# A change to a kernel

A Trainium2 kernel in raw Bass. Each change is traced through the code before it is run; then its result is given, and at the end why.

## The inputs

From the reference program:

~~~python
D_MODEL = 1024
BATCH = 1
SEQ = 256
DEPTH = 1
GRID_W = 64
CTX_LEN = 256
EPS = 1e-6
MLSTM_HEADS = 4
MLSTM_DH = 128
MLSTM_W = MLSTM_HEADS * MLSTM_DH
MLSTM_GATES = 2 * 2 * MLSTM_HEADS
MLSTM_CHUNK = 128
ATTN_Q_HEADS = 8
ATTN_KV_HEADS = 2
ATTN_GROUP = ATTN_Q_HEADS // ATTN_KV_HEADS
ATTN_DH = 64
ATTN_Q_W = ATTN_Q_HEADS * ATTN_DH
ATTN_KV_W = ATTN_KV_HEADS * ATTN_DH
WINDOW = 128
ATTN_BLOCK = 128
ROPE_BASE = 10000.0
ROPE_AXIS_FREQS = ATTN_DH // 4
N_BRANCH = 2
IN_SIZES = (MLSTM_W, MLSTM_W, MLSTM_W, MLSTM_W, MLSTM_GATES,
            ATTN_Q_W, ATTN_KV_W, ATTN_KV_W, N_BRANCH * D_MODEL)
D_IN = 4 * MLSTM_W + MLSTM_GATES + ATTN_Q_W + 2 * ATTN_KV_W + N_BRANCH * D_MODEL
PEER_HEADS = 8
PEER_N_KEYS = 128
PEER_N_EXPERTS = PEER_N_KEYS * PEER_N_KEYS
PEER_KEY_DIM = 256
PEER_HALF = PEER_KEY_DIM // 2
PEER_TOPK = 16
PEER_BLOCK = 128
D_MIX = D_MODEL
D_FOURIER = D_MIX // 4
FOURIER_GROUPS = 4
D_FG = D_FOURIER // FOURIER_GROUPS
HEAD_DIM = 64
CONV_WIDTH = 3
def setup_inputs(seed=0):
    out = dict(first_inputs(seed))
    for name, value in second_inputs(seed + 1).items():
        if name != "x":
            out[name + "_2"] = value
    return out
def setup_inputs(seed=0):
    import zlib
    import numpy as np
    out = dict(_drawn_inputs(seed))
    spreads = {}
    factors = {'mlstm_norm_g': 3.467,
     'attn_q_norm_g': 8.0,
     'attn_k_norm_g': 8.0,
     'attn_sink': 8.0,
     'norm1_2': 3.029,
     'norm2_2': 3.413,
     'rpb_2': 8.0,
     'b_rg_2': 64.0,
     'b_re_2': 8.0}
    for name, (base, spread) in spreads.items():
        noise = np.random.default_rng([zlib.crc32(name.encode()), seed]).standard_normal(out[name].shape)
        drawn = base * np.exp(spread * noise) if base else spread * noise
        out[name] = __import__('jax').numpy.asarray(drawn.astype(out[name].dtype))
    for name, factor in factors.items():
        out[name] = (out[name] * factor).astype(out[name].dtype)
    return out
~~~

## The kernel

This version passes the check below. Parts that the changes do not touch are left out, as marked.

~~~python
from contextlib import ExitStack
import numpy as np
import concourse.bass as bass
from concourse import mybir
F32 = mybir.dt.float32
F32R = mybir.dt.float32r
U32 = mybir.dt.uint32
ALU = mybir.AluOpType
ACT = mybir.ActivationFunctionType
X = mybir.AxisListType.X
P = 128
D = 1024
KD = D // P
T = 256
NT = T // P
# ... lines 16 to 19 left out
SLOTS = 4
HEADS = 4
# ... lines 22 to 25 left out
UNITS = NT * AH
RH = 8
TOPK = 16
NKEY = 128
PICKS = RH * TOPK
UNITS_P = NT * RH
SLOTS_P = NT * PICKS
ROWS_IN = 7
# ... lines 34 to 39 left out
QUADS = NE // QUAD
MAX_ROUNDS = T // ROOM
OUT_PARTS = 4
Q_SLABS = 12
# ... lines 44 to 58 stand in the diff
N_SLABS = S_MOE + QUADS * Q_SLABS
CONSTS = {}
_n = 0
for _name, _w in (("ident", P), ("ones", P), ("tri0", P), ("tri1", P), ("seen0", P), ("seen1", P),
                  ("window", NT * T), ("near", DH), ("cos", NT * 32), ("sin", NT * 32), ("iota", P),
                  ("dft_c", NT * T), ("dft_s", NT * T), ("dch_c", P), ("dch_s", P), ("pairs", 2)):
# ... lines 65 to 79 left out
    _n += _w
N_ROW = _n
# ... lines 82 to 90 stand in the diff
        def sb(name, n, dt=F32):
            return ctx.enter_context(nc.sbuf_tensor(name, [P, n], dt))
# ... lines 93 to 95 left out
        big = sb("big", 20080)
        scratch = sb("scratch", 4096)
        xT = sb("xT", KD * T)
        hT = sb("hT", KD * T)
        hcT = sb("hcT", KD * T)
# ... lines 101 to 110 left out
        ps = ctx.enter_context(nc.psum_tensor("ps", [P, 8 * 512], F32))
        def bank(b, n=512, at=0):
            return ps[:, b * 512 + at:b * 512 + at + n]
# ... lines 114 to 122 left out
        def at(t, o, n):
            return t[:, o:o + n]
# ... lines 125 to 136 left out
        gat = at(big, 7184, 64)
        aqN = at(big, 7248, 1024)
        akN = at(big, 8272, 512)
        avN = at(big, 8784, 512)
# ... lines 141 to 151 left out
        probsT = [at(big, 19052, 512), at(big, 19564, 512), at(hcT, 1536, 512)]
        decay = hcT
        logit = [at(hT, 0, 512), at(hT, 512, 512), at(hcT, 512, 512)]
        probs = [at(hT, 1024, 512), at(hT, 1536, 512), at(hcT, 1024, 512)]
        aN = at(big, 0, 1024)
        mT = at(big, 1024, 1024)
        aT = at(big, 2048, 1024)
# ... lines 159 to 167 stand in the diff
        dots = at(big, 16896, SLOTS_P)
        acts = at(big, 17152, SLOTS_P)
        wsel = at(big, 17408, SLOTS_P)
        diag = [at(big, 17664 + i * P, P) for i in range(DIAGS)]
        top1 = at(big, 18176, 2 * TOPK)
        idx1 = at(big, 18208, 2 * TOPK)
        idx1f = at(big, 18240, 2 * TOPK)
        top2 = at(big, 18272, TOPK)
        pos = at(big, 18288, TOPK)
        posab = at(big, 18304, 2 * TOPK)
# ... lines 178 to 185 stand in the diff
        fN = at(big, 5120, 512)
        hcv = at(big, 5632, 512)
# ... lines 188 to 197 left out
        xN = at(big, 0, NT * D)
# ... lines 199 to 211 left out
        i8 = at(big, M0 + 56, 8).bitcast(U32)
# ... lines 213 to 239 left out
        mod_filled = sem("mod_filled")
        mod_stored = sem("mod_stored")
# ... lines 242 to 247 left out
        bank_filled = sem("bank_filled")
        bank_emptied = sem("bank_emptied")
# ... lines 250 to 275 left out
        turn_stored = sem("turn_stored")
# ... lines 277 to 292 left out
        rscores_filled = sem("rscores_filled")
        rscores_stored = sem("rscores_stored")
# ... lines 295 to 298 left out
        rows_loaded = [sem(f"rows_loaded{i}") for i in range(ROWS_IN)]
# ... lines 300 to 330 left out
        dve_step = sem("dve_step")
        act_step = sem("act_step")
# ... lines 333 to 339 stand in the diff
            return (4, 5, 6, 1, 2, 7, 2)[i]
# ... lines 341 to 349 stand in the diff
            def load(n, slot, value):
                if value is not None:
# ... lines 352 to 355 left out
            for dst, src in ((xT, x_t), (hcT, ctx_t), (col, cols), (row, rows), (cst, consts)):
# ... lines 357 to 379 left out
        def _(pool):
            for s in range(SLOTS_P):
# ... lines 382 to 389 stand in the diff
                    out=uv[b], out_offset=None, in_=peer_uv,
                    in_offset=bass.IndirectOffsetOnAxis(ap=idxu[:, s:s + 1], axis=0)).then_inc(rows_loaded[b], 16)
        @block.scalar
        def _(act):
            steps = [0]
            def step(ins):
                steps[0] += 1
                ins.then_inc(act_step, 1)
# ... lines 398 to 400 left out
            def ada_row(n, buf, b=6):
                act.wait_ge(adarow_filled, n + 1)
                nc.scalar.activation(buf, bank(b), ACT.Copy).then_inc(adarow_stored, 1)
            for n in range(ADA_FIRST):
                ada_row(n, big[:, 0:512])
# ... lines 406 to 413 left out
            unit = [0]
            def empty(dst, func=ACT.Copy, scale=1.0, src=None):
                u = unit[0]
                unit[0] += 1
                act.wait_ge(bank_filled, u + 1)
                b = unit_bank(u)
                nc.scalar.activation(dst, bank(b) if src is None else src(b), func,
# ... lines 421 to 440 stand in the diff
            step(nc.scalar.activation(soft, soft, ACT.Exp, scale=-1.0))
            nc.scalar.activation(soft, soft, ACT.Ln, bias=1.0).then_inc(soft_ready, 1)
            for c in range(2):
                act.wait_ge(kT_filled, c + 1)
                nc.scalar.activation(
                    kTl.rearrange("p (h t) -> p h t", h=HEADS)[:, :, c * P:(c + 1) * P],
                    bank(6 + c).rearrange("p (h t) -> p h t", h=HEADS), ACT.Copy).then_inc(kT_stored, 1)
            for c in range(2):
                empty(aqN[:, c * 512:(c + 1) * 512])
            for c in range(2):
                empty(sigO[:, c * 512:(c + 1) * 512], ACT.Sigmoid)
            def merge_gates(c):
                empty(sigG[:, c * 512:(c + 1) * 512], ACT.Sigmoid)
# ... lines 454 to 460 left out
            for n in range(4):
# ... lines 462 to 466 left out
                nc.scalar.activation(pair[n % 2], bank(1 + n % 2), ACT.Copy).then_inc(smatT_stored, 1)
# ... lines 468 to 473 left out
            def turned(n, dst):
                act.wait_ge(turn_filled, n + 1)
                nc.scalar.activation(dst, bank(turn_bank(n)), ACT.Copy).then_inc(turn_stored, 1)
# ... lines 477 to 480 left out
            def attention(blk):
# ... lines 482 to 492 left out
                def store_turned(u):
# ... lines 494 to 496 left out
                    nc.scalar.activation(probsT[u % 3], bank(2 + u % 2), ACT.Copy).then_inc(probsT_stored, 1)
                first = blk * UNITS
                softmax(first)
                for u in range(first, first + UNITS):
                    if u + 1 < first + UNITS:
# ... lines 502 to 508 stand in the diff
            for n in range(2):
                turned(6 + n, aT[:, n * 512:(n + 1) * 512])
# ... lines 511 to 529 stand in the diff
                g = gsel[:, n * TOPK:(n + 1) * TOPK]
                nc.scalar.activation(g, g, ACT.Exp, accum_out=zsum[:, n:n + 1]).then_inc(texp_ready, 1)
            def weigh(s):
                c = slice(s, s + 1)
                act.wait_ge(dot_ready, s + 1)
                step(nc.scalar.activation(acts[:, c], dots[:, c], ACT.Gelu_apprx_tanh))
                step(nc.scalar.activation(wsel[:, c], acts[:, c], ACT.Copy, scale=gsel[:, c]))
                if s >= DIAGS:
                    act.wait_ge(slot_summed, s - DIAGS + 1)
                nc.scalar.activation(diag[s % DIAGS], ident, ACT.Copy, scale=wsel[:, c]).then_inc(diag_made, 1)
# ... lines 540 to 550 stand in the diff
            norm(3, hcT, lambda k: modc(1, 0, k, 1))
            norm(4, hT, lambda k: modc(1, 0, k, 0))
            for c in range(4):
                empty(kT2[:, c * 512:(c + 1) * 512])
            for c in range(4):
                empty(vN2[:, c * 512:(c + 1) * 512])
            for c in range(2):
                empty(qT2[:, c * 512:(c + 1) * 512])
            empty(fN)
            empty(hcv)
            for c in range(2):
                empty(gbc[:, c * 512:(c + 1) * 512])
            for n, dst in enumerate((tCS[:, 0:512], tCS[:, 512:1024], foT, catT[:, 0:512])):
                act.wait_ge(four_filled, n + 1)
                nc.scalar.activation(dst, bank(n % 2), ACT.Copy).then_inc(four_stored, 1)
# ... lines 566 to 568 left out
            norm(5, hT, lambda k: modc(1, 3, k, 0))
            for t in range(NT):
# ... lines 571 to 579 left out
            with act.Fori(0, n_rounds) as r:
                with act.Fori(0, QUADS) as q:
# ... lines 582 to 585 left out
                    nc.scalar.activation(xg[:, 512:1024], bank(0), ACT.Copy).then_inc(xg_high, 1)
# ... lines 587 to 589 left out
                    nc.scalar.activation(ye[:, 512:1024], bank(1), ACT.Copy).then_inc(ye_high, 1)
# ... lines 591 to 597 left out
        def _(pe):
            def weights(n, i=None):
                v = 16 * (n // SLOTS + 1)
                pe.wait_ge(slab_loaded[n % SLOTS], v if i is None else i * 16 + v)
                return slab[n % SLOTS]
# ... lines 603 to 605 left out
            def mm(*a, signal=None, **kw):
                ins = nc.tensor.matmul(*a, **kw)
                if signal is not None:
                    ins.then_inc(signal, 1)
                elif spent[0]:
                    ins.then_inc(slab_used, 1)
                    spent[0] = False
            def slab_done():
                assert not spent[0]
                spent[0] = True
            def chain(dst, pairs, signal=None):
                for k, (a, b) in enumerate(pairs):
                    last = k == len(pairs) - 1
                    mm(dst, a, b, start=k == 0, stop=last, signal=signal if last else None)
            pe.wait_ge(cond_ready, 1)
            cnd = conds.rearrange("p (k m c) -> p k m c", k=KD, m=2)
            def ada_rows(w, m, b=6):
                w = w.rearrange("p (k n) -> p k n", k=KD)
                for k in range(KD):
                    j = k % 4
                    mm(ps[32 * j:32 * j + 32, b * 512:(b + 1) * 512], cnd[:, k, m, :], w[:, k, :],
                       start=k < 4, stop=k >= 4, signal=adarow_filled if k == KD - 1 else None)
                slab_done()
            def ada_turn(n, buf, o=7 * 512):
                pe.wait_ge(adarow_stored, n + 1)
                if n:
                    pe.wait_ge(mod_stored, n)
                for j in range(4):
                    mm(ps[:, o + 2 * j:o + 2 * j + 2], buf[:, j * P:(j + 1) * P], const("pairs"), start=True, stop=True,
                       signal=mod_filled if j == 3 else None)
            def norm(i):
                b = norm_bank(i)
                sq = scratch[:, (i % 2) * 2048:(i % 2) * 2048 + 2048]
# ... lines 639 to 642 left out
            ada_rows(weights(ada_slab(0)), 0)
# ... lines 644 to 646 left out
            for n in range(ADA_FIRST):
                if n:
                    ada_rows(weights(ada_slab(n)), 0)
                ada_turn(n, big[:, 0:512])
            pe.wait_ge(mod_stored, ADA_FIRST)
            unit = [0]
# ... lines 653 to 659 stand in the diff
                    chain(bank(unit_bank(u), n, o), pairs, bank_filled if i == len(parts) - 1 else None)
            def by_token(h, t, w, n):
                return [(0, n, [(h[:, k * T + t * P:k * T + (t + 1) * P], w[:, k, 0:n]) for k in range(KD)])]
            def by_feature(h, w, j):
                return [(w[:, k, j * P:(j + 1) * P], h[:, k * T:(k + 1) * T]) for k in range(KD)]
# ... lines 665 to 681 stand in the diff
                for t in range(NT):
                    for o in range(0, 512, T):
                        spare.append((s, o, lambda w, t=t, o=o: [(hT[:, k * T + t * P:k * T + (t + 1) * P],
                                                                  w[:, k, o:o + T]) for k in range(KD)]))
            for s in range(S_MG, S_MG + 4):
                for j in range(4):
                    spare.append((s, (j % 2) * T, lambda w, j=j: by_feature(hT, w, j)))
            spare_at = [0]
            def fill_spare(count):
                for _ in range(count):
# ... lines 692 to 694 left out
                    u = unit[0]
                    if o == 0:
                        if u < UNITS_RING + 2:
                            pe.wait_ge(kT_stored, u - UNITS_RING + 1)
                        else:
                            pe.wait_ge(bank_emptied, u - 1)
                    else:
                        unit[0] += 1
                    chain(bank(unit_bank(u), T, o), pairs(k_view(s)), bank_filled if o else None)
                    if last_of_slab:
                        slab_done()
# ... lines 706 to 711 left out
            for c in range(2):
                for h in range(HEADS):
                    ins = nc.tensor.transpose(bank(6 + c, P, h * P), kN[:, (2 + c) * 512 + h * P:(2 + c) * 512 + (h + 1) * P],
                                              ident)
                ins.then_inc(kT_filled, 1)
# ... lines 717 to 723 left out
            for c in range(2):
                pe.wait_ge(kT_stored, c + 1)
                for h in range(HEADS):
                    o = h * T + c * P
                    ins = nc.tensor.matmul(bank(3 * c, P, h * P), qT[:, o:o + P], kTl[:, o:o + P],
                                           start=True, stop=True)
                ins.then_inc(qk_filled, 1)
            for n in range(6):
# ... lines 732 to 736 left out
                for h in range(HEADS):
                    ins = nc.tensor.matmul(ps[:, 4 * 512 + h * 256:4 * 512 + h * 256 + 129],
                                           pair[n % 2][:, h * P:(h + 1) * P], vA[:, c, h, :], start=True, stop=True)
                ins.then_inc(cloc_filled, 1)
                fill_spare(1)
            pe.wait_ge(bank_emptied, unit[0])
            for n in range(4):
# ... lines 744 to 746 left out
                for h in range(HEADS):
                    o = (2 * d + p) * 512 + h * P
                    ins = nc.tensor.transpose(bank(1 + n % 2, P, h * P), decay[:, o:o + P], ident)
                ins.then_inc(smatT_filled, 1)
# ... lines 751 to 759 left out
                for h in range(HEADS):
                    ins = nc.tensor.matmul(ps[:, 6 * 512 + h * 256:6 * 512 + h * 256 + 129],
                                           pair[n % 2][:, h * P:(h + 1) * P], vA[:, 2 + lc, h, :],
                                           start=True, stop=True)
                ins.then_inc(num_filled, 1)
            pe.wait_ge(num_used, 4)
            fill_spare(8)
            def turn(n, srcs):
                for j, s in enumerate(srcs):
                    ins = nc.tensor.transpose(bank(turn_bank(n), P, j * P), s, ident)
                ins.then_inc(turn_filled, 1)
# ... lines 771 to 776 left out
            def attention(blk):
# ... lines 778 to 787 left out
                def values(c, h):
                    if blk == 0:
                        o = (2, 3, 0, 1)[c] * P
                        return avN[:, o:o + P]
# ... lines 792 to 798 left out
                def turn_probs(u):
# ... lines 800 to 802 left out
                    for c in range(4):
                        ins = nc.tensor.transpose(bank(2 + u % 2, P, c * P), probs[u % 3][:, c * P:(c + 1) * P], ident)
                    ins.then_inc(probsT_filled, 1)
                def apply(u):
# ... lines 807 to 810 left out
                    chain(bank(4 + u % 2, P), [(probsT[u % 3][:, c * P:(c + 1) * P], values(c, h))
                                               for c in range(4)], head_filled)
                def ada_turned(n):
# ... lines 814 to 829 stand in the diff
                    if u > first:
                        apply(u - 1)
# ... lines 832 to 838 stand in the diff
                for n in range(2):
                    turn(4 + 2 * i + n, [src[:, t * 512 + j * P:t * 512 + (j + 1) * P]
                                         for j in (2 * n, 2 * n + 1) for t in range(NT)])
            pe.wait_ge(turn_stored, 8)
            for i, src in enumerate((mT, aT)):
                w = weights(S_BM + i).rearrange("p (k n) -> p k n", k=4)
                for b in range(4):
                    for j in range(2):
                        o = (2 * b + j) * P
                        chain(bank(4 * i + b, T, j * T), [(w[:, k, o:o + P], src[:, k * T:(k + 1) * T]) for k in range(4)],
                              branch_filled if (b, j) == (3, 1) else None)
                slab_done()
            def project_out(s0, src):
                for half in range(2):
                    w = weights(s0 + half).rearrange("p (k n) -> p k n", k=KD)
                    for b in range(2):
                        for j in range(2):
                            chain(bank(2 * half + b, T, j * T), by_feature(src, w, 2 * b + j),
                                  y_filled if b and j else None)
                    slab_done()
            pe.wait_ge(merged_ready, 4)
# ... lines 860 to 907 stand in the diff
            w = k_view(S_K2)
            for j in range(4):
                fill([(0, T, by_feature(hT, w, j)), (T, T, by_feature(hcT, w, j))])
            slab_done()
            w = k_view(S_V2)
            for h, t in ((hT, 0), (hT, 1), (hcT, 0), (hcT, 1)):
                fill(by_token(h, t, w, 512))
            slab_done()
            w = k_view(S_Q2)
            for j in range(0, 4, 2):
                fill([(0, T, by_feature(hT, w, j)), (T, T, by_feature(hT, w, j + 1))])
            slab_done()
            w = k_view(S_FH2)
            fill([(t * T, T, [(hT[:, k * T + t * P:k * T + (t + 1) * P], w[:, k, 0:T]) for k in range(KD)])
                  for t in range(NT)])
            fill([(0, T, by_feature(hT, w, 2)), (T, T, by_feature(hT, w, 3))])
            slab_done()
            w = k_view(S_G2)
            for j in range(0, 4, 2):
                fill([(0, T, by_feature(hT, w, j)), (T, T, by_feature(hT, w, j + 1))])
            slab_done()
            pe.wait_ge(bank_emptied, unit[0])
            pe.wait_ge(small2_loaded, 48)
            for n, name in enumerate(("dft_c", "dft_s")):
                tab = const(name)
                for j in range(2):
                    chain(bank(n, T, j * T), [(fN[:, t * T + j * P:t * T + (j + 1) * P], tab[:, t * T:(t + 1) * T])
                                              for t in range(NT)], four_filled if j else None)
            pe.wait_ge(four_stored, 2)
            for j in range(2):
                chain(bank(0, T, j * T), [(const("dch_c"), tCS[:, j * T:(j + 1) * T]),
# ... lines 939 to 949 left out
            pe.wait_ge(turn_stored, 14)
# ... lines 951 to 966 left out
            pe.wait_ge(turn_stored, 18)
# ... lines 968 to 971 left out
            with pe.Fori(0, n_rounds) as r:
                with pe.Fori(0, QUADS) as q:
                    t = r * QUADS + q
                    ring = r * (QUADS * Q_SLABS // SLOTS) + q * (Q_SLABS // SLOTS)
# ... lines 976 to 996 left out
                    for f in range(4):
                        ins = nc.tensor.transpose(bank(2, P, f * P), he[:, f * P:(f + 1) * P], ident)
                    ins.then_inc(heT_filled, 1)
# ... lines 1000 to 1021 left out
        def _(dve):
            V = nc.vector
            steps = [0]
            def step(ins):
                steps[0] += 1
                ins.then_inc(dve_step, 1)
# ... lines 1028 to 1036 left out
            def norm(i, src, dst, g, scale):
                b = norm_bank(i)
                dve.wait_ge(norm_sum, i + 1)
                step(V.tensor_scalar(rstd[:, :], bank(b, T), 1.0 / D, EPS, ALU.mult, ALU.add))
                V.reciprocal(rstd[:, :], rstd[:, :]).then_inc(norm_inv, 1)
                if scale is None:
                    step(V.tensor_copy(gain[:, :], g))
                else:
                    step(V.tensor_scalar(gain[:, :], scale, 1.0, None, ALU.add))
                    step(V.tensor_tensor(gain[:, :], gain[:, :], g, ALU.mult))
                dve.wait_ge(norm_rstd, i + 1)
                for k in range(KD):
                    V.scalar_tensor_tensor(out=dst[:, k * T:(k + 1) * T], in0=src[:, k * T:(k + 1) * T],
                                           scalar=gain[:, k:k + 1], in1=rstd[:, :], op0=ALU.mult,
                                           op1=ALU.mult).then_inc(norm_scaled if scale is not None else norm_done, 1)
            squares(0, xT)
            squares(1, hcT)
            md = mod.rearrange("p (n c) -> p n c", c=2)
            def ada(n, b=7, o=0):
                dve.wait_ge(mod_filled, n + 1)
                V.tensor_tensor(md[:, 4 * n:4 * (n + 1), :], bank(b, 8, o).rearrange("p (j c) -> p j c", c=2),
                                colv("b_ada")[:, 4 * n:4 * (n + 1)].unsqueeze(2).broadcast_to([P, 4, 2]),
                                ALU.add).then_inc(mod_stored, 1)
            for n in range(ADA_FIRST):
                ada(n)
            dve.wait_ge(mod_stored, ADA_FIRST)
            norm(0, xT, hT, colv("g_mix"), modp(0, 1, 0))
            dve.wait_ge(norm_scaled, KD)
            norm(1, hcT, hcT, colv("g_mix"), modp(0, 1, 1))
# ... lines 1066 to 1070 left out
            mst = L2[:, 272:296]
            exin, exout = L2[:, 296:400], L2[:, 400:504]
# ... lines 1073 to 1078 stand in the diff
                for d in range(2):
                    for p in range(4):
                        c = (p, p ^ 1)[d]
                        ins = V.tensor_tensor(v3(dst)[:, d, p, :], g4[:, c, d, gi, :], bg[:, d, gi, :], ALU.add)
            ins.then_inc(gates_biased, 1)
# ... lines 1084 to 1100 left out
            dve.wait_ge(bank_filled, 12)
            for n in range(8):
# ... lines 1103 to 1107 left out
                ins = V.tensor_reduce(rmax[:, 4 * n:4 * n + 4], rowb, X, ALU.max)
                if p >= 2:
                    dst = h3(decay[:, (2 * d + p - 2) * 512:(2 * d + p - 1) * 512])
                    ins = V.tensor_tensor(dst, rowb, const(f"seen{d}").unsqueeze(1).broadcast_to([P, HEADS, P]), ALU.add)
                ins.then_inc(rrow_used, 1)
            dve.wait_ge(rrow_used, 8)
            for n in range(4):
                ins = V.tensor_reduce(lmax[:, 4 * n:4 * n + 4], h3(decay[:, n * 512:(n + 1) * 512]), X, ALU.max)
# ... lines 1116 to 1204 left out
            dve.wait_ge(bank_emptied, 16)
# ... lines 1206 to 1214 left out
            dve.wait_ge(bank_emptied, 18)
# ... lines 1216 to 1237 left out
            def attention(blk, dst):
# ... lines 1239 to 1273 left out
                for u in range(first, first + UNITS):
                    if u >= first + 2:
                        finish(u - 2)
# ... lines 1277 to 1283 stand in the diff
            dve.wait_ge(branch_filled, 2)
            dve.wait_ge(bank_emptied, UNITS_B1)
# ... lines 1286 to 1301 left out
                        dve.wait_ge(x_updated, n * KD + j)
                        square(i, xT, j - 1)
# ... lines 1304 to 1311 stand in the diff
                step(V.match_replace(src, val[:, 0:8], src, BIG_NEG))
                step(V.max(val[:, 8:16], src))
                step(V.max_index(idx[:, 8:16], val[:, 8:16], src))
            q3 = lambda a: a.rearrange("p (q k) -> p q k", q=2)
# ... lines 1316 to 1332 stand in the diff
                step(V.tensor_copy(posab, posab.bitcast(U32)))
                step(V.tensor_tensor(tmpl, q3(posab).unsqueeze(3).broadcast_to(shape), i16, ALU.is_equal))
                step(V.tensor_tensor(tmpl, tmpl, q3(idx1f).unsqueeze(2).broadcast_to(shape), ALU.mult))
                step(V.tensor_reduce(found, peek.rearrange("p (n a) -> p n a", a=TOPK), X, ALU.add))
                step(V.scalar_tensor_tensor(out=idxf, in0=found[:, 0:TOPK], scalar=float(NKEY), in1=found[:, TOPK:2 * TOPK],
                                            op0=ALU.mult, op1=ALU.add))
                V.tensor_copy(idxu[:, n * TOPK:(n + 1) * TOPK], idxf).then_inc(idx_ready, 1)
                V.tensor_scalar(gsel[:, n * TOPK:(n + 1) * TOPK], top2, top2[:, 0:1], None,
                                ALU.subtract).then_inc(top_ready, 1)
                dve.wait_ge(top_ready, n + 1)
            def share(n):
                g = gsel[:, n * TOPK:(n + 1) * TOPK]
                dve.wait_ge(texp_ready, n + 1)
                step(V.reciprocal(zsum[:, n:n + 1], zsum[:, n:n + 1]))
                V.tensor_scalar(g, g, zsum[:, n:n + 1], None, ALU.mult).then_inc(gsel_ready, 1)
# ... lines 1348 to 1366 stand in the diff
            residual(1, 0, 5, 4, src=4)
            norm(3, hcT, hcT, colv("g1"), modp(1, 1, 1))
            dve.wait_ge(norm_scaled, 4 * KD)
            norm(4, xT, hT, colv("g1"), modp(1, 1, 0))
# ... lines 1371 to 1373 left out
            dve.wait_ge(bank_emptied, UNITS_B1 + UNITS_Q + UNITS_B2)
# ... lines 1375 to 1387 left out
            norm(5, xT, hT, colv("g2"), modp(1, 4))
            nr = NG + NE
            V.memset(lgp, BIG_NEG)
            for t in range(NT):
# ... lines 1392 to 1458 left out
def constants():
    f = np.float32
    c = np.zeros((P, N_CONST), f)
    def put(name, a):
        o, w = CONSTS[name]
        c[:, o:o + w] = np.asarray(a, f).reshape(P, w)
# ... lines 1465 to 1482 left out
    put("cos", np.cos(ang.astype(np.float64)))
    put("sin", np.sin(ang.astype(np.float64)))
    put("iota", np.broadcast_to(p[None, :], (P, P)))
    th = 2 * np.pi * (tok[:, :, None] * k[None, None, :] % T) / T
    put("dft_c", np.cos(th) / 16.0)
    put("dft_s", np.sin(th) / 16.0)
# ... lines 1489 to 1491 left out
    put("dch_c", np.where(same, np.cos(th), 0) / 8.0)
    put("pairs", (p[:, None] % 32) == np.arange(2)[None, :])
    put("dch_s", np.where(same, -np.sin(th), 0) / 8.0)
    return c
def kernel(**inputs):
# ... lines 1497 to 1502 left out
    def put(n, w):
        w = by_rows(w).reshape(P, -1)
        slabs[n, :, :w.shape[1]] = w
    for m, name in enumerate(("w_ada", "w_ada_2")):
        for s in range(ADA_SLABS):
            put(ada_slab(m * ADA_SLABS + s), a[name][0][:, s * 512:(s + 1) * 512])
    w = a["w_in"][0]
    put(S_Q, w[:, 0:512])
    put(S_K, w[:, 512:1024])
    put(S_V, w[:, 1024:1536])
    put(S_O, w[:, 1536:2048])
    put(S_GKV, np.concatenate([w[:, 2048:2064], w[:, 2576:2832]], axis=1))
# ... lines 1515 to 1521 stand in the diff
        put(S_OUT + s, a["w_out"][0][:, s * 512:(s + 1) * 512])
        put(S_OUT2 + s, a["w_out_2"][0][:, s * 512:(s + 1) * 512])
    w = a["w_in_2"][0]
    put(S_Q2, w[:, 256:768])
    put(S_K2, w[:, 768:1280])
    put(S_V2, w[:, 1280:1792])
    put(S_FH2, np.concatenate([w[:, 0:256], w[:, 2304:2560]], axis=1))
    put(S_G2, w[:, 1792:2304])
    for q in range(QUADS):
        es = slice(q * QUAD, (q + 1) * QUAD)
        s0 = S_MOE + q * Q_SLABS
        for b, name in enumerate(("w_gate_2", "w_up_2")):
            w = a[name][0, es].reshape(QUAD, 4, 2, P, 512).transpose(1, 3, 0, 2, 4)
            slabs[s0 + 4 * b:s0 + 4 * b + 4] = w.reshape(4, P, SLAB)
        w = a["w_down_2"][0, es].reshape(QUAD, 4, P, D).transpose(1, 2, 0, 3)
# ... lines 1537 to 1542 left out
    for i, n in enumerate(("c", "c_ctx", "c_2", "c_ctx_2")):
# ... lines 1544 to 1552 left out
    subk = a["peer_sub_keys"][0].transpose(3, 0, 1, 2).reshape(P, -1)
# ... lines 1554 to 1571 left out
~~~

## The check

Each version is built for the chip and then run in the instruction-level simulator with its race detector on. The run must end, and the outputs must be finite and agree with the reference within bounds. A version can fail by a data race, a semaphore race, a deadlock, NaN or inf, wrong values, a read of memory that it has not written, or a refusal by the build. The simulator fills memory that was never written with NaN and refuses most reads of bytes that still belong to an earlier tile.

## Change 1, to the kernel above

~~~diff
--- before.py
+++ after.py
@@ -44,15 +44,16 @@
 ADA_SLABS = 6 * D // 512
 ADA_FIRST = 4
 S_ADA = 0
-S_K, S_V, S_GKV, S_Q, S_AQ, S_O, S_MG = (ADA_FIRST + i for i in range(7))
-ADA_MIX = 12
-ADA_LATE = ADA_FIRST + ADA_MIX
+S_K, S_V, S_GKV, S_Q = (ADA_FIRST + 3 * i for i in range(4))
+ADA_EARLY = 8
+ADA_MIXED = ADA_FIRST + ADA_EARLY
+S_AQ, S_O, S_MG = S_Q + 3, S_Q + 4, S_Q + 5
 S_ADA2 = S_MG + 4
-S_BM = S_ADA2 + ADA_MIX
+S_BM = S_ADA2 + 2 * ADA_SLABS - ADA_MIXED
 S_BA = S_BM + 1
 S_OUT = S_BA + 1
 S_QUERY = S_OUT + 2
-S_K2 = S_QUERY + 12
+S_K2 = S_QUERY + 4
 S_V2, S_Q2, S_FH2, S_G2 = (S_K2 + i for i in range(1, 5))
 S_OUT2 = S_G2 + 1
 S_MOE = S_OUT2 + 2
@@ -82,9 +83,11 @@
 def ada_slab(n):
     if n < ADA_FIRST:
         return S_ADA + n
-    if n < ADA_LATE:
-        return S_ADA2 + n - ADA_FIRST
-    return S_QUERY + 3 * ((n - ADA_LATE) // 2) + 1 + (n - ADA_LATE) % 2
+    if n < ADA_MIXED:
+        return S_K + 3 * ((n - ADA_FIRST) // 2) + 1 + (n - ADA_FIRST) % 2
+    return S_ADA2 + n - ADA_MIXED
+QUERY_AT = (5, 10, 15, 20, 44, 49, 54, 59, 108, 113, 118, 123)
+SCORES_AT = (24, 64, 128)
 def two_block_kernel(nc, w_stream, cond, x_t, ctx_t, ctx2_t, consts, cols, rows, sub_keys, rpb,
                      peer_uv, w_four, w_router, out):
     with ExitStack() as ctx:
@@ -159,9 +162,9 @@
         merged = at(big, 3072, 2048)
         tmpm = [at(big, 5120, 512), at(big, 5632, 512)]
         sigG = scratch
-        qTr = at(big, 0, 4096)
-        subk = at(big, 4096, 2048)
-        sc = [at(scratch, 0, 2048), at(scratch, 2048, 2048)]
+        qTr = at(big, 18688, 1024)
+        subk = at(scratch, 2048, 2048)
+        sc = [at(scratch, 0, 1024), at(scratch, 1024, 1024)]
         xtok = at(big, 14336, NT * D).rearrange("p (t d) -> p t d", t=NT)
         idxu = at(big, 16384, SLOTS_P).bitcast(U32)
         gsel = at(big, 16640, SLOTS_P)
@@ -178,8 +181,8 @@
         found = at(big, 18336, 2 * TOPK)
         idxf = at(big, 18368, TOPK)
         zsum = at(big, 18384, UNITS_P)
-        uv = [at(big, (3 + i) % ROWS_IN * 2 * D, 2 * D) for i in range(ROWS_IN)]
-        ada_buf = [at(hcT, i * 512, 512) for i in range(2)]
+        uv = [at(big, i * 2 * D, 2 * D) for i in range(ROWS_IN)]
+        ada_buf = [at(scratch, i * 512, 512) for i in range(2)]
         kT2 = at(big, 0, 2048)
         vN2 = at(big, 2048, 2048)
         qT2 = at(big, 4096, 1024)
@@ -333,7 +336,8 @@
         pool_step = sem("pool_step")
         block = ctx.enter_context(nc.Block())
         UNITS_B1 = 4 + 4 + 4 + 2 + 2 + 2 + 8
-        RING_Q = 5
+        RING_E = 5
+        RING_Q = 2
         UNITS_RING = 4 + 4 + 4 + 2
         UNITS_Q = 8
         def norm_bank(i):
@@ -341,9 +345,11 @@
         def unit_bank(u):
             if UNITS_RING <= u < UNITS_B1:
                 return 6 + u % 2
-            return (u - UNITS_B1) % RING_Q if UNITS_B1 <= u < UNITS_B1 + UNITS_Q else u % 8
+            if u < UNITS_B1 + UNITS_Q:
+                return u % (RING_E if u < UNITS_RING else RING_Q)
+            return u % 8
         def turn_bank(n):
-            return n if n < 8 else n - 8 if n < 12 else n - 12
+            return n if n < 8 else n % 2 if n < 12 else n - 12
         UNITS_B2 = 14
         @block.sync
         def _(sp):
@@ -382,8 +388,6 @@
                 b = s % ROWS_IN
                 if s % TOPK == 0:
                     pool.wait_ge(idx_ready, s // TOPK + 1)
-                if s == 4:
-                    pool.wait_ge(rscores_stored, 4 * NT)
                 if s >= ROWS_IN:
                     pool.wait_ge(slot_summed, s - ROWS_IN + 1)
                 nc.gpsimd.indirect_dma_start(
@@ -421,20 +425,27 @@
                                      scale=scale).then_inc(bank_emptied, 1)
             norm(0, hT, lambda k: modc(0, 0, k, 0))
             norm(1, hcT, lambda k: modc(0, 0, k, 1))
+            def early_rows(i):
+                for j in range(2):
+                    ada_row(ADA_FIRST + 2 * i + j, ada_buf[j], 6 + j)
             for c in (2, 3, 0, 1):
                 empty(kN[:, c * 512:(c + 1) * 512], scale=KEY_SCALE)
+            early_rows(0)
             for c in (2, 3, 0, 1):
                 empty(vA[:, c, :, 0:P], src=lambda b: bank(b).rearrange("p (h v) -> p h v", h=HEADS))
+            early_rows(1)
             for c in (2, 3, 0, 1):
                 u = unit[0]
                 unit[0] += 1
                 act.wait_ge(bank_filled, u + 1)
-                nc.scalar.activation(gat[:, c * 16:(c + 1) * 16], bank(u % 8, 16), ACT.Copy)
-                nc.scalar.activation(akN[:, c * P:(c + 1) * P], bank(u % 8, P, 16), ACT.Copy)
-                nc.scalar.activation(avN[:, c * P:(c + 1) * P], bank(u % 8, P, 16 + P),
+                nc.scalar.activation(gat[:, c * 16:(c + 1) * 16], bank(unit_bank(u), 16), ACT.Copy)
+                nc.scalar.activation(akN[:, c * P:(c + 1) * P], bank(unit_bank(u), P, 16), ACT.Copy)
+                nc.scalar.activation(avN[:, c * P:(c + 1) * P], bank(unit_bank(u), P, 16 + P),
                                      ACT.Copy).then_inc(bank_emptied, 1)
+            early_rows(2)
             for c in range(2):
                 empty(qT[:, c * 512:(c + 1) * 512])
+            early_rows(3)
             soft = small[:, 64:96]
             act.wait_ge(gates_biased, 1)
             step(nc.scalar.activation(soft, small[:, 32:64], ACT.Abs))
@@ -502,7 +513,7 @@
                         softmax(u + 1)
                     store_turned(u)
                     if blk == 0 and u % 4 != 3:
-                        ada_row(ADA_FIRST + u // 4 * 3 + u % 4, hcT[:, 0:512])
+                        ada_row(ADA_MIXED + u // 4 * 3 + u % 4, hcT[:, 0:512])
             attention(0)
             for n in range(2):
                 turned(4 + n, mT[:, n * 512:(n + 1) * 512])
@@ -511,19 +522,18 @@
             act.wait_ge(y_filled, 2)
             act.dma_start(subk, sub_keys).then_inc(subk_loaded, 16)
             norm(2, hT, lambda k: modc(0, 3, k, 0))
-            for s in range(4):
-                for c in range(2):
-                    empty(qTr[:, (2 * s + c) * 512:(2 * s + c + 1) * 512])
-                for j in range(2):
-                    ada_row(ADA_LATE + 2 * s + j, ada_buf[j], 6 + j)
-            for t in range(NT):
-                for b in range(4):
-                    act.wait_ge(rscores_filled, t * 4 + b + 1)
-                    nc.scalar.activation(sc[t][:, b * 512:(b + 1) * 512], bank(4 * t + b),
+            def queries_out(c):
+                empty(qTr[:, c * 512:(c + 1) * 512])
+            def scores_out(s):
+                for t in range(NT):
+                    act.wait_ge(rscores_filled, 2 * s + t + 1)
+                    nc.scalar.activation(sc[t][:, s % 2 * 512:(s % 2 + 1) * 512], bank(2 + t),
                                          ACT.Copy).then_inc(rscores_stored, 1)
+            queries_out(0)
+            queries_out(1)
+            scores_out(0)
             for n in range(4):
                 turned(8 + n, xtok[:, n // 2, (n % 2) * 512:(n % 2 + 1) * 512])
-            act.wait_ge(mod_filled, 2 * ADA_SLABS)
             act.dma_start(hcT[:, :], ctx2_t).then_inc(ctx2_loaded, 16)
             def expose(n):
                 act.wait_ge(top_ready, n + 1)
@@ -540,11 +550,16 @@
             expose(0)
             expose(1)
             for n in range(UNITS_P):
-                if n + 2 < UNITS_P:
-                    expose(n + 2)
                 act.wait_ge(gsel_ready, n + 1)
                 for k in range(TOPK):
-                    weigh(n * TOPK + k)
+                    s = n * TOPK + k
+                    weigh(s)
+                    if k == TOPK - 1 and n + 2 < UNITS_P:
+                        expose(n + 2)
+                    if s - 1 in QUERY_AT[1::2]:
+                        queries_out(QUERY_AT.index(s - 1) // 2 % 2)
+                    if s - 1 in SCORES_AT:
+                        scores_out(1 + SCORES_AT.index(s - 1))
             act.wait_ge(slot_summed, SLOTS_P)
             for dst, src in ((bias2, rpb), (wf, w_four), (wr, w_router)):
                 act.dma_start(dst, src).then_inc(small2_loaded, 16)
@@ -653,7 +668,7 @@
             def fill(parts, after=None):
                 u = unit[0]
                 unit[0] += 1
-                ring = RING_Q if UNITS_B1 <= u < UNITS_B1 + UNITS_Q else 8
+                ring = RING_E if u < UNITS_RING else 8
                 if u >= ring:
                     pe.wait_ge(bank_emptied, u - ring + 1)
                 for i, (o, n, pairs) in enumerate(parts):
@@ -665,17 +680,32 @@
             def k_view(n, width=512):
                 return weights(n)[:, 0:KD * width].rearrange("p (k n) -> p k n", k=KD)
             tiles = ((hT, 0), (hT, 1), (hcT, 0), (hcT, 1))
-            for s, width in ((S_K, 512), (S_V, 512), (S_GKV, 272)):
+            def early_turns(i):
+                for j in range(2):
+                    ada_turn(ADA_FIRST + 2 * i + j, ada_buf[j], 5 * 512 + 8 * j)
+            def early_rows(i):
+                for j in range(2):
+                    n = ADA_FIRST + 2 * i + j
+                    ada_rows(weights(ada_slab(n)), 0, 6 + j)
+            for i, (s, width) in enumerate(((S_K, 512), (S_V, 512), (S_GKV, 272))):
                 w = k_view(s, width)
                 for n, (h, t) in enumerate(tiles):
                     if s == S_K and n % 2 == 0:
                         pe.wait_ge(norm_done, (n // 2 + 1) * KD)
                     fill(by_token(h, t, w, width))
+                    if i and n == 1:
+                        early_turns(i - 1)
                 slab_done()
+                early_rows(i)
             w = k_view(S_Q)
             for j in range(0, 4, 2):
                 fill([(0, T, by_feature(hT, w, j)), (T, T, by_feature(hT, w, j + 1))])
+                if j == 0:
+                    early_turns(2)
             slab_done()
+            early_rows(3)
+            early_turns(3)
+            pe.wait_ge(mod_stored, ADA_MIXED)
             pe.wait_ge(bank_emptied, unit[0])
             spare = []
             for s in (S_AQ, S_O):
@@ -814,16 +844,16 @@
                     if n >= mixed[0]:
                         ada_turn(n, hcT[:, 0:512])
                         mixed[0] = n + 1
-                mixed = [ADA_FIRST]
+                mixed = [ADA_MIXED]
                 scores(first)
                 scores(first + 1)
                 for u in range(first, first + UNITS):
                     if blk == 0:
-                        n = ADA_FIRST + u // 4 * 3 + u % 4
+                        n = ADA_MIXED + u // 4 * 3 + u % 4
                         if u:
                             ada_turned(n - 1)
                         if u % 4 != 3:
-                            ada_rows(weights(ada_slab(n)), n // ADA_SLABS)
+                            ada_rows(weights(ada_slab(n)), 1)
                     turn_probs(u)
                     if u + 2 < first + UNITS:
                         scores(u + 2)
@@ -832,7 +862,7 @@
                 apply(first + UNITS - 1)
             pe.wait_ge(turn_stored, 4)
             attention(0)
-            pe.wait_ge(mod_stored, ADA_LATE)
+            pe.wait_ge(mod_stored, 2 * ADA_SLABS)
             pe.wait_ge(m_ready, 1)
             pe.wait_ge(head_stored, UNITS)
             for i, src in enumerate((hN, aN)):
@@ -860,48 +890,51 @@
             project_out(S_OUT, merged)
             norm(2)
             pe.wait_ge(norm_done, 3 * KD)
-            def late_turn(n):
-                ada_turn(n, ada_buf[n % 2], 5 * 512 + 8 * (n % 2))
-            for s in range(4):
-                w = k_view(S_QUERY + 3 * s)
-                late = ADA_LATE + 2 * s
-                for j in range(0, 4, 2):
-                    fill([(0, T, by_feature(hT, w, j)), (T, T, by_feature(hT, w, j + 1))])
-                    if s and j == 0:
-                        late_turn(late - 2)
-                        late_turn(late - 1)
-                slab_done()
-                for j in range(2):
-                    ada_rows(weights(ada_slab(late + j)), 1, 6 + j)
-            late_turn(2 * ADA_SLABS - 2)
-            late_turn(2 * ADA_SLABS - 1)
-            pe.wait_ge(mod_stored, 2 * ADA_SLABS)
-            pe.wait_ge(bank_emptied, unit[0])
+            def query(c):
+                u = UNITS_B1 + c // 2
+                if c % 2 == 0 and c >= 4:
+                    pe.wait_ge(bank_emptied, u - RING_Q + 1)
+                w = k_view(S_QUERY + c // 4)
+                chain(bank(unit_bank(u), T, (c % 2) * T), by_feature(hT, w, c % 4), bank_filled if c % 2 else None)
+                if c % 4 == 3:
+                    slab_done()
+            def key_scores(s):
+                pe.wait_ge(bank_emptied, UNITS_B1 + 2 * s + 2)
+                if s:
+                    pe.wait_ge(rscores_stored, 2 * s)
+                for t in range(NT):
+                    for j in range(4):
+                        ins = nc.tensor.matmul(bank(2 + t, P, j * P), qTr[:, j * T + t * P:j * T + (t + 1) * P],
+                                               subk[:, (4 * s + j) * P:(4 * s + j + 1) * P], start=True, stop=True)
+                    ins.then_inc(rscores_filled, 1)
+            for c in range(4):
+                query(c)
+            unit[0] += UNITS_Q
             pe.wait_ge(subk_loaded, 16)
-            for t in range(NT):
-                for b in range(4):
-                    for j in range(4):
-                        hp = 4 * b + j
-                        ins = nc.tensor.matmul(bank(4 * t + b, P, j * P), qTr[:, hp * T + t * P:hp * T + (t + 1) * P],
-                                               subk[:, hp * P:(hp + 1) * P], start=True, stop=True)
-                    ins.then_inc(rscores_filled, 1)
-            pe.wait_ge(rscores_stored, 8)
+            key_scores(0)
+            for n in range(4):
+                if n >= 2:
+                    pe.wait_ge(turn_stored, 8 + n - 1)
+                turn(8 + n, [hT[:, (4 * (n % 2) + k) * T + (n // 2) * P:(4 * (n % 2) + k) * T + (n // 2 + 1) * P]
+                             for k in range(4)])
+            pe.wait_ge(turn_stored, 12)
             zeros512 = cst[:, CONSTS["window"][0]:CONSTS["window"][0] + 512]
             pe.wait_ge(zeros_ready, 1)
             def open_sums():
                 for b in range(4):
                     mm(bank(4 + b), ones, zeros512, start=True, stop=True)
-            for n in range(4):
-                turn(8 + n, [hT[:, (4 * (n % 2) + k) * T + (n // 2) * P:(4 * (n % 2) + k) * T + (n // 2 + 1) * P]
-                             for k in range(4)])
             open_sums()
             for s in range(SLOTS_P):
-                t = s // PICKS
+                t = s // TOPK % NT
                 pe.wait_ge(diag_made, s + 1)
                 for c in range(KD):
                     o = (4 + c // 2) * 512 + (c % 2) * T + t * P
                     mm(ps[:, o:o + P], uv[s % ROWS_IN][:, D + c * P:D + (c + 1) * P], diag[s % DIAGS], start=False,
                        stop=True, skip_group_check=True, signal=slot_summed if c == KD - 1 else None)
+                if s in QUERY_AT:
+                    query(4 + QUERY_AT.index(s))
+                if s in SCORES_AT:
+                    key_scores(1 + SCORES_AT.index(s))
             norm(3)
             norm(4)
             pe.wait_ge(norm_done, 5 * KD)
@@ -1073,6 +1106,8 @@
             v3 = lambda t: t.rearrange("p (d c h) -> p d c h", d=2, c=4)
             g4 = gat.rearrange("p (c d g h) -> p c d g h", c=4, d=2, g=2)
             bg = rowv("b_gates").rearrange("p (d g h) -> p d g h", d=2, g=2)
+            for n in range(ADA_FIRST, ADA_MIXED):
+                ada(n, 5, 8 * (n % 2))
             dve.wait_ge(bank_emptied, 12)
             dve.wait_ge(norm_done, 2 * KD)
             for gi, dst in ((0, li), (1, fg)):
@@ -1277,7 +1312,7 @@
                     if u + 2 < first + UNITS:
                         logits(u + 2)
                     if blk == 0 and u and (u - 1) % 4 != 3:
-                        ada(ADA_FIRST + (u - 1) // 4 * 3 + (u - 1) % 4)
+                        ada(ADA_MIXED + (u - 1) // 4 * 3 + (u - 1) % 4)
                 finish(first + UNITS - 2)
                 finish(first + UNITS - 1)
             attention(0, aN)
@@ -1304,8 +1339,6 @@
             residual(0, 0, 2, 2)
             norm(2, xT, hT, colv("g_ffn"), modp(0, 4))
             V.memset(cst[:, CONSTS["window"][0]:CONSTS["window"][0] + 512], 0.0).then_inc(zeros_ready, 1)
-            for n in range(ADA_LATE, 2 * ADA_SLABS):
-                ada(n, 5, 8 * (n % 2))
             def top16(src, val, idx):
                 step(V.max(val[:, 0:8], src))
                 step(V.max_index(idx[:, 0:8], val[:, 0:8], src))
@@ -1316,17 +1349,21 @@
             shape = [P, 2, TOPK, TOPK]
             tmpl = peek.rearrange("p (q k a) -> p q k a", q=2, k=TOPK)
             i16 = iota[:, 0:TOPK].unsqueeze(1).unsqueeze(1).broadcast_to(shape)
-            def choose(n):
-                t, h = n // RH, n % RH
-                for q in range(2):
-                    hp = 2 * h + q
-                    top16(sc[t][:, hp * P:(hp + 1) * P], top1[:, q * TOPK:(q + 1) * TOPK],
-                          idx1.bitcast(U32)[:, q * TOPK:(q + 1) * TOPK])
-                cand = sc[t][:, h * 256:(h + 1) * 256]
+            def cand_of(n):
+                o = n // NT // 2 % 2 * 512 + n // NT % 2 * 256
+                return sc[n % NT][:, o:o + 256]
+            def search_half(n, q):
+                if q == 0:
+                    dve.wait_ge(rscores_stored, n // NT // 2 * 2 + n % NT + 1)
+                top16(cand_of(n)[:, q * P:(q + 1) * P], top1[:, q * TOPK:(q + 1) * TOPK],
+                      idx1.bitcast(U32)[:, q * TOPK:(q + 1) * TOPK])
+            def search_sums(n):
+                cand = cand_of(n)
                 step(V.tensor_tensor(cand.rearrange("p (a b) -> p a b", a=TOPK),
                                      top1[:, 0:TOPK].unsqueeze(2).broadcast_to([P, TOPK, TOPK]),
                                      top1[:, TOPK:2 * TOPK].unsqueeze(1).broadcast_to([P, TOPK, TOPK]), ALU.add))
                 top16(cand, top2, pos.bitcast(U32))
+            def look_up(n):
                 step(V.tensor_copy(idx1f, idx1.bitcast(U32)))
                 step(V.tensor_scalar(posab.bitcast(U32)[:, 0:TOPK], pos.bitcast(U32), 4, None, ALU.logical_shift_right))
                 step(V.tensor_scalar(posab.bitcast(U32)[:, TOPK:2 * TOPK], pos.bitcast(U32), 15, None, ALU.bitwise_and))
@@ -1348,19 +1385,25 @@
             def dot(s):
                 dve.wait_ge(rows_loaded[s % ROWS_IN], 16 * (s // ROWS_IN + 1))
                 u = uv[s % ROWS_IN][:, 0:D]
-                V.tensor_tensor_reduce(out=u, in0=u, in1=xtok[:, s // PICKS, :], scale=1.0, scalar=0.0, op0=ALU.mult,
+                V.tensor_tensor_reduce(out=u, in0=u, in1=xtok[:, s // TOPK % NT, :], scale=1.0, scalar=0.0, op0=ALU.mult,
                                        op1=ALU.add, accum_out=dots[:, s:s + 1]).then_inc(dot_ready, 1)
-            dve.wait_ge(rscores_stored, 4)
-            choose(0)
-            choose(1)
-            dve.wait_ge(rscores_stored, 8)
+            for n in range(2):
+                search_half(n, 0)
+                search_half(n, 1)
+                search_sums(n)
+                look_up(n)
             dve.wait_ge(turn_stored, 12)
             for n in range(UNITS_P):
-                if n + 2 < UNITS_P:
-                    choose(n + 2)
                 share(n)
                 for k in range(TOPK):
                     dot(n * TOPK + k)
+                    if n + 2 < UNITS_P:
+                        if k == 1 or k == 5:
+                            search_half(n + 2, k // 4)
+                        if k == 9:
+                            search_sums(n + 2)
+                        if k == 13:
+                            look_up(n + 2)
             dve.wait_ge(ctx2_loaded, 16)
             squares(3, hcT)
             dve.wait_ge(slot_summed, SLOTS_P)
@@ -1515,7 +1558,7 @@
     put(S_AQ, w[:, 2064:2576])
     for s in range(4):
         put(S_MG + s, w[:, 2832 + s * 512:2832 + (s + 1) * 512])
-        put(S_QUERY + 3 * s, a["peer_w_query"][0][:, s * 512:(s + 1) * 512])
+        put(S_QUERY + s, a["peer_w_query"][0][:, s * 512:(s + 1) * 512])
     put(S_BM, a["w_branch_m"][0])
     put(S_BA, a["w_branch_a"][0])
     for s in range(2):
~~~

### Trace

1. The hunks in order.
   - Slab constants: S_K..S_Q are spaced by 3, ADA_EARLY=8, ADA_MIXED=12, and the query slabs become adjacent.
   - `ada_slab`: new mapping, plus `QUERY_AT` and `SCORES_AT`.
   - Buffers: `qTr` at big 18688, `subk` and `sc` in `scratch`, `uv[i]` at i*2048, `ada_buf` in `scratch`.
   - Banks: RING_E=5, RING_Q=2, new `unit_bank` and `turn_bank`.
   - Pool: the `rscores_stored` wait is removed.
   - ACT: early ada rows, later query and score evacuations, `expose` moved, the `mod_filled` wait removed.
   - PE: early rows and turns, queries and key scores inside the slot loop, `t = s // TOPK % NT`.
   - DVE: eight early `ada`, and `choose` split into pieces between dots.
   - Host: query slabs at `S_QUERY + s`.

2. Slab order. S_K=4 with ada 5,6; S_V=7 with 8,9; S_GKV=10 with 11,12; S_Q=13 with 14,15. Then AQ=16, O=17, MG=18..21, ADA2=22..33, BM=34, BA=35, OUT=36,37, QUERY=38..41, K2=42. `ada_slab(12)`=22 and `ada_slab(23)`=33. PE consumes in that order, and the host writes through the same names. `mm` adds `slab_used` at the next unsignalled matmul. After the Q slab, `early_rows(3)` supplies it; after those rows, `early_turns(3)` with j=0 does. After query(15) at s=123, the next mm is slot 124 with c=0. The assertion in `slab_done` always sees a cleared flag.

3. Early banks. Units 0..13 take `u % 5`, banks 0..4, and fill waits `bank_emptied, u - 4`. Can the ada rows in banks 6,7 overwrite unevacuated data? Row 4 follows `ada_turn(3)`, which waited `adarow_stored` 4. Bank 7 is free after `mod_stored, ADA_FIRST`. Row 6 reuses bank 6 after turn 4 waited `adarow_stored` 5. Norm 0 and 1 use banks 4 and 5; `norm_done` 16 is awaited before unit 2. In bank 5, turn 5 waits `mod_stored` 5, so DVE has finished reading turn 4. The Trainium skill demands separation by bank and quadrant, and this gives it.

4. Can the early order deadlock? ACT runs K empties, rows 4,5, V empties, rows 6,7, GKV, rows 8,9, qT, rows 10,11. PE turn 4 after unit 5 needs ACT through unit 3 and row 4, all filled. Unit 9 needs `bank_emptied` 5, which precedes ACT's rows 6,7. Turns 8,9 come after unit 12, which needs only 8. Turns 10,11 need `adarow_stored` 12, whose ACT predecessors are units 12,13, already filled. DVE runs `ada(4)`..`ada(11)` before `gates_biased`, and ACT reaches its wait for that after row 11. No cycle appears.

5. `ada_buf` at scratch 0..1023. Norm 0 squares stood there; PE's norm matmuls precede `adarow_filled` 5, and the Trainium skill states that matmuls complete in program order. Row 6 into buffer 0 waits `adarow_filled` 7, issued after turn 4. Could `qT` live there? Some views are left out, but the kN, vA, qT, kTl and sigO sizes 2048+2064+1024+1024+1024 give 7184, exactly where `gat` starts in `big`. The inferred layout keeps them off scratch.

6. Attention: n=12+u//4*3+u%4. u=0 gives 12, u=6 gives 17, u=14 gives 23; u=15 turns 23. PE, ACT and DVE use identical formulas, m=1 is right for all twelve, and PE then waits `mod_stored` 24.

7. `subk` at scratch 2048..4095 is loaded after `y_filled` 2. sigG stood there; DVE read it before `merged_ready` 4, which precedes project_out. Norm 2 squares occupy 0..2047 only. `squares(3)` later overwrites subk: DVE's n=15 search waited `rscores_stored` 3*2+1+1=8, so key_scores(3) has finished reading. This closes.

8. Queries. Units 26..33 alternate banks 0,1. query(4) at s=5 waits `bank_emptied` 27. query(8) at 44 waits 29, given by ACT after weigh(11). query(14) at 118 waits 32; ACT emptied unit 31 after weigh(60). `key_scores(1)` at 24 waits 30, given after weigh(21). `key_scores(3)` at 128 waits 34, given after weigh(124). ACT writes qTr for unit 28 after its `bank_filled`, behind key_scores(0) on PE; units 30 and 32 likewise follow key_scores(1) and (2).

9. Scores. Banks 2,3; s=1 waits `rscores_stored` 2. `sc` halves: group 2 overwrites half 0 after weigh(65), needing dot_ready 66, while the last use for n=3 came after dot(25). Group 3 overwrites half 1 after weigh(129); its last use, n=7, came after dot(89). `cand_of(n)`: n=7 is t=1, head 3, offset 512+256, group 1 and j=2,3, matching qTr and subk. DVE's waits for groups 1,2,3 come after dots 33,97,161, later than ACT's 25,65,129. No deadlock.

10. `expose(n+2)` moves after weigh(16n+15). It needs top_ready n+3, raised after dot(16n+13); share(n+2) follows dot(16n+31). `t`, the xtok index and the search all use n % 2 for the tile, so no token is mixed.

11. Pool's removed wait guarded uv slots over the old qTr and subk. Now uv covers big 0..14335, and aT, merged and tmpm are dead before `idx_ready` 1, through rscores, PE and `y_filled`. xtok begins at 14336.

12. The turns use banks 0,1 after key_scores(0) waited `bank_emptied` 28; n=2 waits turn_stored 9, n=3 waits 10, and `pe.wait_ge(turn_stored, 12)` precedes query(4). The hcT load lost its `mod_filled` wait, but ada_buf has left hcT, and turn_filled 12 lies behind every PE read of it. hT must survive until s=123: `norm(4)` writes it only after DVE waits `slot_summed` 256. Then norm 3 and 4 use banks 1,2, both evacuated by rscores_stored 8 and bank_emptied 34. The first later fill is unit 34 in bank 2, after norm_done 40.

13. Does qTr at 18688..19711 meet a live view? zsum ends at 18400 and probsT is dead. The definition of `peek` (512 columns) is left out; it cannot be in hT, nor in the old qTr or subk ranges, since the old choose(0) ran while those were live. The printed lines place nothing live in qTr's range.

14. Forecast: a pass. The riskiest new access is the overwrite of `sc` and `qTr` inside the slot loop, closed by ACT's waits on `dot_ready` and `bank_filled`. The residual doubt is the unprinted address of `peek` and other hidden views.

Verdict before the run: it passes the check (chance of passing: 79 in 100).

### Result

The version passed the check. It also gave the right result on a Trainium2 chip.

## Why change 1 passed

A near version deadlocked:

~~~text
DeadlockException: Deadlock detected!
simulate(): machine quiescent with 54 timeline(s) still parked — deadlock:
  core 0 I-11094: parked on SemWait { wait: SyncWait { sync_type: semaphore, id: 104, ant_name: Some("slab_used"), wait_mode: sem_ge_reg, wait_value: None, wait_reg: Some("SP_tmp_67") }, receive_overhead_ns: 0 }
  core 0 I-1610: parked on SemWait { wait: SyncWait { sync_type: semaphore, id: 167, ant_name: Some("top_ready"), wait_mode: sem_ge_imm, wait_value: Some(3), wait_reg: None }, receive_overhead_ns: 8 }
[cut]
~~~

From that version to this one:

~~~diff
--- before.py
+++ after.py
@@ -551,10 +551,10 @@
             expose(1)
             for n in range(UNITS_P):
-                if n + 2 < UNITS_P:
-                    expose(n + 2)
                 act.wait_ge(gsel_ready, n + 1)
                 for k in range(TOPK):
                     s = n * TOPK + k
                     weigh(s)
+                    if k == TOPK - 1 and n + 2 < UNITS_P:
+                        expose(n + 2)
                     if s - 1 in QUERY_AT[1::2]:
                         queries_out(QUERY_AT.index(s - 1) // 2 % 2)
~~~

The order most easily broken is where ACT calls `expose(n + 2)`. It waits for `top_ready`, which `look_up(n + 2)` raises only after `dot(16n+13)`. The gather ring has `ROWS_IN` = 7 slots, and Pool issues row `s` only after `slot_summed` reaches s-6.

In the near version, ACT calls `expose(2)` before `weigh(0)`. DVE can run `dot(0)` to `dot(6)`. `dot(7)` then needs `rows_loaded[0]` at 32, and gather 7 waits for `slot_summed` 1. That needs `diag_made` 1 from `weigh(0)`, which stands behind `expose(2)`. The message shows I-1610 parked on `top_ready` 3, the value `expose(2)` awaits. The `slab_used` wait is likely downstream, because PE stops before later queries consume their slabs.

The kept line is `if k == TOPK - 1 and n + 2 < UNITS_P:`, placed after `weigh(s)`. For n=0, `look_up(2)` follows `dot(13)`, whose gather needs `slot_summed` 7. `weigh(0)` to `weigh(6)` supply that, and all of them precede `expose(2)`. The exposure is still early enough, because `share(2)` comes only after `dot(31)`. The rule comes from the code: a wait on an in-order engine must not precede that engine's own work on which the awaited increment depends.

The trace in hindsight. The forecast was right. Step 10 decided it: it placed `top_ready` n+3 after `dot(16n+13)` and `share(n+2)` after `dot(16n+31)`, and both recount correctly. It did not trace the seven-slot gather ring that makes an earlier `expose` deadlock, and step 14 named the `sc` and `qTr` overwrites as riskiest instead. Step 5 rested on inferred buffer placement, and step 13 on the unprinted address of `peek`. The simulator pass settles both for the checked run, and the chip run gave the right result.

To carry over. When producer work is spread between the slots of a gather ring, place the consumer engine's wait after enough of that engine's own slot work to let the ring reach the producer. Count this with the ring depth, and check that the wait's result still arrives before its next user.
